# A change to a kernel

A Trainium2 kernel in raw Bass. Each change is traced through the code before it is run; then its result is given, and at the end why.

## The inputs

From the reference program:

~~~python
D_MODEL = 1024
BATCH = 1
SEQ = 512
DEPTH = 2
DEC_BATCH = 1
DEC_SEQ = 1024
PAST_LEN = 128
HEAD_DIM = 64
A_HEADS = 8
A_KV_HEADS = 2
A_GROUP = A_HEADS // A_KV_HEADS
WINDOW = 128
BLOCK = 128
N_BUCKETS = 32
MAX_DIST = 128
B_HEADS = 4
B_NOPE = 64
B_ROPE = 32
B_V = 64
Q_RANK = 192
KV_RANK = 128
ROPE_THETA = 10000.0
Q_BLOCK = 128
C_HEADS = 4
GRID_W = 64
KH_MAX = 8
KW = 16
A_W = A_HEADS * HEAD_DIM
A_KV_W = A_KV_HEADS * HEAD_DIM
B_W = B_HEADS * B_V
C_W = C_HEADS * HEAD_DIM
MIX_W = A_W + B_W + C_W
IN_SIZES = (A_W, A_KV_W, A_KV_W, A_W,
            Q_RANK, KV_RANK, B_ROPE, B_W,
            C_W, C_W, C_W, C_W)
IN_W = sum(IN_SIZES)
DEEPNORM_ALPHA = (2 * DEPTH) ** 0.25
DEEPNORM_BETA = (8 * DEPTH) ** -0.25
LN_EPS = 1e-5
RMS_EPS = 1e-6
NEG = -1e30
kernel_name = 'hybrid_parallel_heads_encoder'
_drawn_inputs = setup_inputs
def setup_inputs(seed: int = 0) -> dict:
    key = jax.random.key(seed)
    ks = jax.random.split(key, 20)
    f32 = jnp.float32
    nrm = lambda k, shape: jax.random.normal(k, shape, dtype=f32)
    col_scale = jnp.concatenate([
        jnp.full((n,), DEEPNORM_BETA if i in (2, 10) else 1.0, dtype=f32)
        for i, n in enumerate(IN_SIZES)])
    return {
        'x_prompt': nrm(ks[0], (BATCH, SEQ, D_MODEL)),
        'x_sample': nrm(ks[1], (DEC_BATCH, DEC_SEQ, D_MODEL)),
        'ln_in_g': 1.0 + 0.02 * nrm(ks[2], (D_MODEL,)),
        'ln_in_b': 0.02 * nrm(ks[3], (D_MODEL,)),
        't5_table': 0.1 * nrm(ks[4], (N_BUCKETS, A_HEADS)),
        'w_in': nrm(ks[5], (DEPTH, D_MODEL, IN_W)) * (D_MODEL ** -0.5) * col_scale,
        'w_uq': nrm(ks[6], (DEPTH, Q_RANK, B_HEADS * (B_NOPE + B_ROPE))) * (Q_RANK ** -0.5),
        'q_norm_g': 1.0 + 0.02 * nrm(ks[7], (DEPTH, Q_RANK)),
        'kv_norm_g': 1.0 + 0.02 * nrm(ks[8], (DEPTH, KV_RANK)),
        'w_uk': nrm(ks[9], (DEPTH, KV_RANK, B_HEADS * B_NOPE)) * (KV_RANK ** -0.5),
        'w_uv': nrm(ks[10], (DEPTH, KV_RANK, B_HEADS * B_V)) * (KV_RANK ** -0.5) * DEEPNORM_BETA,
        'sink': 0.5 * nrm(ks[11], (DEPTH, A_HEADS)),
        'rpb': 0.1 * nrm(ks[12], (DEPTH, C_HEADS, 2 * KH_MAX - 1, 2 * KW - 1)),
        'w_out': nrm(ks[13], (DEPTH, MIX_W, D_MODEL)) * (MIX_W ** -0.5) * DEEPNORM_BETA,
        'ln_g': 1.0 + 0.02 * nrm(ks[14], (DEPTH, D_MODEL)),
        'ln_b': 0.02 * nrm(ks[15], (DEPTH, D_MODEL)),
    }
def setup_inputs(seed=0):
    import zlib
    import numpy as np
    out = dict(_drawn_inputs(seed))
    spreads = {}
    factors = {'ln_in_g': 2.79,
     'ln_in_b': 2.975,
     't5_table': 8.0,
     'w_uq': 7.892,
     'q_norm_g': 8.0,
     'kv_norm_g': 8.0,
     'w_uk': 8.0,
     'w_uv': 6.987,
     'sink': 64.0,
     'rpb': 8.0,
     'w_out': 3.045}
    for name, (base, spread) in spreads.items():
        noise = np.random.default_rng([zlib.crc32(name.encode()), seed]).standard_normal(out[name].shape)
        drawn = base * np.exp(spread * noise) if base else spread * noise
        out[name] = __import__('jax').numpy.asarray(drawn.astype(out[name].dtype))
    for name, factor in factors.items():
        out[name] = (out[name] * factor).astype(out[name].dtype)
    return out
~~~

## The kernel

This version passes the check below. Parts that the changes do not touch are left out, as marked.

~~~python
from contextlib import ExitStack
import numpy as np
import concourse.bass as bass
from concourse import mybir
F32 = mybir.dt.float32
F32R = mybir.dt.float32r
BF16 = mybir.dt.bfloat16
ALU = mybir.AluOpType
ACT = mybir.ActivationFunctionType
AX = mybir.AxisListType
P = 128
DM = 1024
KC = DM // P
DEPTH = 2
SEQ_LEN = (512, 1024, 512, 1024)
RUNS = len(SEQ_LEN)
NTILES = tuple(n // P for n in SEQ_LEN)
TMAX = max(SEQ_LEN)
# ... lines 19 to 23 left out
A_HEADS, A_KV = 8, 2
WINDOW, N_BUCKETS, MAX_DIST = 128, 32, 128
B_HEADS, NOPE, ROPE, Q_RANK, KV_RANK = 4, 64, 32, 192, 128
BD = NOPE + ROPE
# ... lines 28 to 36 left out
UW = 256
# ... lines 38 to 48 left out
TOEP_OFF = (0, -8, -16)
TOEP_ROWS, TOEP_COLS = 23, 64
class Numbered:
    def __init__(self, keys):
        self.number = {k: i + 1 for i, k in enumerate(keys)}
        self.total = len(self.number)
    def __getitem__(self, key):
        return self.number[key]
# ... lines 57 to 63 left out
        if key[0] not in ("S", "PT"):
# ... lines 65 to 72 left out
def b_units(s):
    return [("B", qt, h) for qt in range(NTILES[s]) for h in range(B_HEADS)]
PHASES = ("AC", "B")
def ac_units(s):
    return a_units(s) + c_units(s)
def units_of(phase, s):
    return {"AC": ac_units, "B": b_units}[phase](s)
def key_tiles(u, s):
    if u[0] == "A":
        return min(u[1] + 2, NTILES[s]) - max(u[1] - 1, 0)
    if u[0] == "C":
        return 2 if NTILES[s] == 4 else 3
    return NTILES[s]
def halves_of(u, s):
    n = key_tiles(u, s)
    return [range(c, min(c + 4, n)) for c in range(0, n, 4)]
def halves_in_order(ph, s):
    U = units_of(ph, s)
    return [(u, hf) for j in range(0, len(U), 2) for hf in range(len(halves_of(U[j], s))) for u in U[j:j + 2]]
# ... lines 92 to 96 left out
def latent_order(s):
    NT = NTILES[s]
    return [x for t in range(NT + 2) for x in (("latT", t), ("bq", t - 2)) if 0 <= x[1] < NT]
def out_order(s):
    NT = NTILES[s]
    return [(u, t) for u in range(2) for t in range(NT)] + [(u, t + 2 - u) for t in range(NT + 1) for u in (2, 3)
                                                            if 0 <= t + 2 - u < NT]
# ... lines 104 to 133 stand in the diff
    (x_in, ln_in_g, ln_in_b, t5_table, w_in, w_uq, q_norm_g, kv_norm_g, w_uk, w_uv, sink, rpb,
     w_out, ln_g, ln_b, c_ident, c_onehot, c_pen, c_mask, c_cos, c_sin) = ins
    t5row = nc.dram_tensor("t5row", (A_HEADS, 512), F32, kind="Internal").ap()
    rpb_pad = nc.dram_tensor("rpb_pad", (DEPTH, C_HEADS, TOEP_ROWS, TOEP_COLS), F32, kind="Internal").ap()
    rpb_col = nc.dram_tensor("rpb_col", (DEPTH, C_HEADS, 3, 16, TOEP_ROWS, 32), F32, kind="Internal").ap()
# ... lines 139 to 141 left out
    def sb(name, shape, dt=F32, stack=None):
        return (stack or ctx).enter_context(nc.sbuf_tensor(name, shape, dt))
    def sem(name):
        return ctx.enter_context(nc.semaphore(name))
    with ctx:
# ... lines 147 to 159 left out
        w_stage = sb("w_stage", [P, 2, KC // 2, UW])
        cos = sb("cos", [P, NTMAX, 16])
        sin = sb("sin", [P, NTMAX, 16])
        biasA0 = sb("biasA0", [P, 2, 384])
        nsink = sb("nsink", [P, DEPTH * A_HEADS])
        sink_in = sb("sink_in", [P, DEPTH * A_HEADS])
        nmax = sb("nmax", [P, STAT_COLS])
        psums = sb("psums", [P, STAT_COLS])
        rinv = sb("rinv", [P, STAT_COLS])
# ... lines 169 to 181 left out
        with ExitStack() as st:
            pt_sb = sb("pt_sb", [P, 4, 512], F32, st)
            with ExitStack() as st2:
                biasA = sb("biasA", [P, 3, 2, 384], F32, st2)
                maskC = sb("maskC", [P, 12, 384], mybir.dt.uint16, st2)
# ... lines 187 to 192 stand in the diff
                wuv_sb = sb("wuv_sb", [P, 256], F32, st2)
                gq0 = sb("gq0", [P, 1], F32, st2)
                gq1 = sb("gq1", [P, 1], F32, st2)
                gkv = sb("gkv", [P, 1], F32, st2)
                pB = sb("pB", [P, 3, TMAX], F32, st2)
                cqT0, cqT1 = pB[:, 0, :], pB[:, 1, :]
                ckvT = sb("ckvT", [P, TMAX], F32, st2)
                vB = sb("vB", [P, NTMAX, 256], F32, st2)
                qB_lo = sb("qB_lo", [P, B_HEADS, TMAX], F32R, st2)
                qtok = sb("qtok", [P, NTMAX, B_HEADS * BD], F32, st2)
                rope_q = sb("rope_q", [P, 2, 4, B_HEADS * 16], F32, st2)
        onehot, pen = qkC[0:N_BUCKETS, 0, 0:512], qkC[0:A_HEADS, 0, 512:1024]
        t5_sb = qkC[0:N_BUCKETS, 1, 0:A_HEADS]
# ... lines 206 to 212 stand in the diff
        bank = [psum[:, b, :] for b in range(8)]
        S_WIDE = [(0, 1), (2, 3)]
        uses = BankUses()
        mm = [0]
        def take_mm(key):
            uses.take(key, mm[0] % 4)
            mm[0] += 1
        for s, NT in enumerate(NTILES):
# ... lines 221 to 223 left out
            for u in IN_UNITS:
# ... lines 225 to 227 left out
                else:
                    order = feature_order(s, u)
                    for n, (c, j) in enumerate(order):
                        if u == "cg" and n == len(order) - 1:
                            for i, a in enumerate(ac_units(s)[:EARLY]):
                                uses.take(("S", s, a, 0), i % 4)
# ... lines 234 to 238 left out
            for ph in PHASES:
# ... lines 240 to 251 left out
                U = units_of(ph, s)
# ... lines 253 to 270 left out
        unit_index = {}
        half_list = [[x for ph in PHASES for x in halves(s, ph)] for s in range(RUNS)]
        for s in range(RUNS):
            half_index.update({(s, x): n for n, x in enumerate(half_list[s])})
            unit_index.update({(s, x): n % STAT_COLS for n, x in enumerate(x for ph in PHASES for x in units_of(ph, s))})
        def copied_by_act(s, u, hf):
            return half_index[s, (u, hf)] % 2 == 0
        all_units = [(s, u) for s in range(RUNS) for ph in PHASES for u in units_of(ph, s)]
        all_groups = [(s, ph, g) for s in range(RUNS) for ph in PHASES for g in range(len(units_of(ph, s)) // 4)]
        bank_full = [sem(f"bank{b}_full") for b in range(8)]
        bank_free = [sem(f"bank{b}_free") for b in range(8)]
        xin_loaded = [sem(f"xin{i}_loaded") for i in range(NTMAX)]
        w_loaded = [sem(f"w_half{i}_loaded") for i in range(2)]
        w_hi_done = [sem(f"w_half{i}_high") for i in range(2)]
        w_split = [sem(f"w_half{i}_split") for i in range(2)]
        lat_done = sem("lat_done")
        b_hi_done = sem("b_hi_done")
        x_hi_done = sem("x_hi_done")
        silu_done = sem("silu_done")
        bt_ms, bt_sqrt, bt_scaled = sem("bt_ms"), sem("bt_sqrt"), sem("bt_scaled")
        rope_k_done, rope_q_done = sem("rope_k_done"), sem("rope_q_done")
        sink_loaded, mask_loaded = sem("sink_loaded"), sem("mask_loaded")
# ... lines 293 to 304 stand in the diff
        ln_gain, ln_last, pre_gain, pre_gb = sem("ln_gain"), sem("ln_last"), sem("pre_gain"), sem("pre_gb")
        dve_step, pool_step = sem("dve_step"), sem("pool_step")
        pre_const, pre_t5, pre_rpb = sem("pre_const"), sem("pre_t5"), sem("pre_rpb")
        ident_loaded = sem("ident_loaded")
        pre_x = [sem(f"pre_x{n}") for n in range(12)]
        pre_mm, pre_neg, pre_scr = sem("pre_mm"), sem("pre_neg"), sem("pre_scr")
        pre_y = [sem(f"pre_y{c}") for c in range(4)]
        pre_yp = sem("pre_yp")
        pre_ln = [sem("pre_ln_" + n) for n in ("stat", "sqrt", "coef", "norm", "out")]
        pre_mem = sem("pre_mem")
        pre_pool, biasA0_loaded, rpb_spread = sem("pre_pool"), sem("biasA0_loaded"), sem("rpb_spread")
        probs_no = Numbered(all_units)
# ... lines 317 to 323 stand in the diff
        sink_no = Numbered([(s, u) for s in range(RUNS) for u in a_units(s)])
        biasC_no = Numbered([(s, u) for s in range(RUNS) for u in c_units(s)])
        ln_no = Numbered([(s, t) for s in range(RUNS) for t in range(NTILES[s])])
        qtok_no = lat_no = ln_no
        b_hi_no = Numbered([x for s in range(RUNS) for x in [("latT", s, t) for t in range(NTILES[s])] +
# ... lines 329 to 338 left out
        def last_gate(s):
            c, j = feature_order(s, "cg")[-1]
            return gate_no[s, "cg", c, j]
        def weight_parts(i, hf):
            u, k = UNITS[i], slice(4 * hf, 4 * hf + 4)
            hi, lo = w_hi[:, i % 2, k, :], w_lo[:, i % 2, k, :]
            if u not in HEADS_MIXED:
                w = P if u == "ak" else UW
                return [(w_stage[:, hf, :, 0:w], hi[:, :, 0:w], lo[:, :, 0:w])]
            src = w_stage[:, hf, :, :].rearrange("p k (g h n) -> p k g h n", g=2, h=2)
            hi, lo = (x.rearrange("p k (h g n) -> p k h g n", g=2, h=2) for x in (hi, lo))
            return [(src[:, :, :, j, :], hi[:, :, j, :, :], lo[:, :, j, :, :]) for j in range(2)]
        def split_low(eng, s, i, hf):
            eng.wait_ge(w_hi_done[hf], split_no[s, UNITS[i]])
            for src, hi, lo in weight_parts(i, hf):
                last = eng.tensor_tensor(lo, src, hi.bitcast(F32), ALU.subtract)
            last.then_inc(w_split[hf], 1)
        def wait_full(eng, key):
            b, n, _ = uses[key]
            eng.wait_ge(bank_full[b], n + 1)
            return bank[b]
# ... lines 360 to 371 left out
        def reversed_keys(ap, k0, n):
            return ap[:, 383 - k0:(383 - k0 - n) if k0 + n < 384 else None:-1]
# ... lines 374 to 396 left out
        def b_prelude(pe, s, NT, products):
# ... lines 398 to 421 left out
            for t in range(NT):
                pe.wait_ge(rope_q_done, qtok_no[s, t])
                ps = wait_free(pe, ("bqT", s, t))
                for h in range(B_HEADS):
                    last = nc.tensor.transpose(ps[0:BD, h * P:(h + 1) * P], qtok[:, t, h * BD:(h + 1) * BD], ident[:, :])
                last.then_inc(full(("bqT", s, t)), 1)
# ... lines 428 to 431 left out
        def _(pe):
            def products(key, out, part, pairs):
                for n, (w, x) in enumerate(pairs):
                    last = nc.tensor.matmul(out, w, x, start=(n == 0 and part != 1), stop=(n == len(pairs) - 1 and part != 0))
                if part != 0:
                    last.then_inc(full(key), 1)
            def transposes(s, kind, t):
                for hf in range(2):
                    key = (kind, s, t, hf)
                    ps = wait_free(pe, key)
                    for j in range(4):
                        c = 4 * hf + j
                        last = nc.tensor.transpose(ps[:, j * P:(j + 1) * P], x_place[t][:, c * P:(c + 1) * P], ident[:, :])
                    last.then_inc(full(key), 1)
# ... lines 446 to 470 left out
            def score(s, i, u):
                ring = 2 if dense_wide(u[0], s) else 4
                if i >= ring:
                    old = units_of("B" if u[0] == "B" else "AC", s)[i - ring]
                    if u[0] == "B":
                        pe.wait_ge(probs_done, probs_no[s, old])
                    else:
                        pe.wait_ge(score_done, score_no[s, old])
                if u[0] == "B":
                    _, qt, h = u
                    for c in range(SEQ_LEN[s] // 512):
                        ps = wait_free(pe, ("S", s, u, c))
                        qh, ql = qB_hi[0:BD, h, q_tile(qt)], qB_lo[0:BD, h, q_tile(qt)]
                        kh, kl = kB_hi[0:BD, h, 512 * c:512 * (c + 1)], kB_lo[h // 2][0:BD, h % 2, 512 * c:512 * (c + 1)]
                        products(("S", s, u, c), ps[:, :], None, [(qh, kh), (qh, kl), (ql, kh)])
                    return
                ps = wait_free(pe, ("S", s, u, 0))
                n = key_tiles(u, s) * P
                if u[0] == "A":
                    _, qt, kv, t = u
                    rows = slice(64 * kv, 64 * kv + 64)
                    k0 = max(qt - 1, 0) * P
                    w, x = qA[rows, t, q_tile(qt)], kA[rows, k0:k0 + n]
                else:
                    _, h, w_ = u
                    rb, b = divmod(w_, 4)
                    rows = slice(64 * (h % 2), 64 * (h % 2) + 64)
# ... lines 498 to 500 left out
                nc.tensor.matmul(ps[:, 0:n], w, x, start=True, stop=True).then_inc(full(("S", s, u, 0)), 1)
            def wait_copied(s, half):
                if copied_by_act(s, *half):
                    pe.wait_ge(pt_act, pt_act_no[s, half])
                else:
                    pe.wait_ge(pt_dve, pt_dve_no[s, half])
# ... lines 507 to 514 stand in the diff
                        wait_copied(s, half_list[s][before])
                    for c in halves_of(u, s)[hf]:
                        last = nc.tensor.transpose(ps[:, (c % 4) * P:(c % 4 + 1) * P], src[:, c * P:(c + 1) * P], ident[:, :])
                    last.then_inc(full(("PT", s, u, hf)), 1)
            def value_tile(s, u, c):
                if u[0] == "A":
                    _, qt, kv, t = u
                    return hT[:, max(qt - 1, 0) + c, H_AV + 64 * kv:H_AV + 64 * kv + 64]
                if u[0] == "C":
# ... lines 524 to 527 left out
            def values(s, ph, j):
                okey = ("O", s, ph, j // 2)
# ... lines 530 to 532 left out
                pair = units_of(ph, s)[2 * j:2 * j + 2]
                nk = key_tiles(pair[0], s)
                cols = slice(P * (j % 2), P * (j % 2) + P)
                for hf, chunks in enumerate(halves_of(pair[0], s)):
                    for u in pair:
                        wait_copied(s, (u, hf))
                    for c in chunks:
                        for k, u in enumerate(pair):
# ... lines 541 to 549 stand in the diff
                    last = nc.tensor.transpose(bank[b][:, 256 + P * m:256 + P * m + P], rinv_wide[:, P * m:P * m + P], ident[:, :])
                last.then_inc(bank_full[b], 1)
            for s, NT in enumerate(NTILES):
                def x_tiles(tiles):
                    for t in tiles:
# ... lines 555 to 570 left out
                def first_scores(n):
                    if n == len(feature_order(s, "cg")) - 1:
                        for u in ("aq1", "ak"):
                            wait_read(pe, last_use(s, u))
                        for i in range(EARLY):
# ... lines 576 to 585 left out
                for ph in PHASES:
                    U = units_of(ph, s)
# ... lines 588 to 604 left out
                for n, t in out_order(s):
# ... lines 606 to 610 left out
                    if n == 0:
                        pe.wait_ge(o_split, 2 * ln_no[s, t] - 1)
                    for h in range(2):
                        if n == 0 and h == 1:
                            pe.wait_ge(o_split, 2 * ln_no[s, t])
# ... lines 616 to 620 left out
        def _(act):
            def norm_rows(sems, buf, k):
                act.wait_ge(sems[2], k + 1)
                nc.scalar.activation(buf, buf, ACT.Identity, bias=ln_nm[:, k % 12:k % 12 + 1], scale=ln_rs[:, k % 12:k % 12 + 1]).then_inc(sems[3], 1)
            def norm_sqrt(sems, k):
                act.wait_ge(sems[0], k + 1)
                nc.scalar.activation(ln_sd[:, k % 12:k % 12 + 1], ln_mv[:, k % 12, 1:2], ACT.Sqrt, bias=eps[:, 0:1]).then_inc(sems[1], 1)
# ... lines 628 to 643 left out
            def exp_unit(s, i, u):
                n = key_tiles(u, s) * P
                j = unit_index[s, u]
                act.wait_ge(score_done, score_no[s, u])
                if u[0] == "B":
                    if i >= 3:
                        old = units_of("B", s)[i - 3]
                        wait_full(act, ("PT", s, old, len(halves_of(old, s)) - 1))
                    nc.scalar.activation(pB[:, i % 3, 0:n].rearrange("p (b n) -> p b n", n=512), b_scores(s, i), ACT.Exp, bias=nmax[:, j:j + 1], scale=-1.0,
                                         accum_out=psums[:, j:j + 1]).then_inc(probs_done, 1)
                else:
# ... lines 655 to 661 stand in the diff
                    ps = wait_full(act, ("PT", s, u, hf))
                    n = len(halves_of(u, s)[hf]) * P
                    nc.scalar.activation(pt_sb[:, half_index[s, (u, hf)] % 4, 0:n], ps[:, 0:n], ACT.Copy).then_inc(pt_act, 1)
            layer_ln = (ln_stat, ln_sqrt, ln_coef, ln_norm)
            def norm_last_rows(s):
# ... lines 667 to 671 left out
            def split_high(s, i):
# ... lines 673 to 677 left out
                for hf in range(2):
                    pieces[hf] += weight_pieces(u, hf)
                    act.wait_ge(w_loaded[hf], 16 * pieces[hf])
                    for src, hi, _ in weight_parts(i, hf):
                        last = nc.scalar.activation(hi, src, ACT.Copy)
                    last.then_inc(w_hi_done[hf], 1)
            for s, NT in enumerate(NTILES):
# ... lines 685 to 698 left out
                for i, u in enumerate(IN_UNITS):
# ... lines 700 to 709 left out
                    if u in GATE_UNITS:
                        for c, j in feature_order(s, u):
# ... lines 712 to 717 left out
                            if g > 2:
                                act.wait_ge(silu_done, g - 2)
# ... lines 720 to 722 left out
                    elif u not in TOKEN_UNITS:
# ... lines 724 to 727 left out
                        for c, j in feature_order(s, u):
# ... lines 729 to 734 left out
                            src = ps
                            if u == "cq":
                                dst = dst.rearrange("p (w r x) -> p r w x", w=4, x=16)
                                src = ps.rearrange("p (r w x) -> p r w x", w=4, x=16)
                            nc.scalar.activation(dst, src, ACT.Copy, scale=scale).then_inc(free(key), 1)
# ... lines 740 to 750 left out
                for ph in PHASES:
                    U = units_of(ph, s)
# ... lines 753 to 776 left out
                                                 ACT.Copy).then_inc(b_hi_done, 1)
                    for i in range(len(U) + LAG_T):
                        if 0 <= i - LAG_T < len(U):
                            if dense_wide(ph, s):
                                for u in U[i // 2 * 2 - 2:i // 2 * 2]:
# ... lines 782 to 790 stand in the diff
                        k = slice(4 * h, 4 * h + 4)
                        nc.scalar.activation(x_hi[:, k, q_tile(t)], gT[:, k, q_tile(t)], ACT.Copy).then_inc(o_hi_done, 1)
                split_high(s, NU - 3)
                split_high(s, NU - 2)
# ... lines 795 to 799 left out
        def _(dve):
# ... lines 801 to 810 left out
            def norm_coef(sems, k):
                dve.wait_ge(sems[1], k + 1)
                link(nc.vector.reciprocal(ln_rs[:, k % 12:k % 12 + 1], ln_sd[:, k % 12:k % 12 + 1]))
                nc.vector.tensor_scalar(ln_nm[:, k % 12:k % 12 + 1], ln_mv[:, k % 12, 0:1], ln_rs[:, k % 12:k % 12 + 1], -1.0,
                                        ALU.mult, ALU.mult).then_inc(sems[2], 1)
            def norm_gain(norm, gain, buf, k, g):
                dve.wait_ge(norm, k + 1)
                nc.vector.tensor_tensor(buf, buf, g, ALU.mult).then_inc(gain, 1)
# ... lines 819 to 840 left out
            def low_part(s, t):
                for hf in range(2):
                    key = ("xT", s, t, hf)
                    dve.wait_ge(x_hi_done, xh_no[key])
                    c = slice(4 * hf, 4 * hf + 4)
                    nc.vector.tensor_tensor(x_lo[:, c, q_tile(t)], bank[uses[key][0]].rearrange("p (c n) -> p c n", c=4),
                                            x_hi[:, c, q_tile(t)].bitcast(F32), ALU.subtract).then_inc(free(key), 1)
            def bound_scores(s, i, u):
                n, j = key_tiles(u, s) * P, unit_index[s, u]
                if u[0] == "B":
                    for c in range(SEQ_LEN[s] // 512):
                        wait_full(dve, ("S", s, u, c))
                    nc.vector.tensor_reduce(nmax[:, j:j + 1], b_scores(s, i), AX.XY, ALU.min).then_inc(score_done, 1)
                    return
                ps = wait_full(dve, ("S", s, u, 0))
                if i >= P_SLOTS:
                    wait_full(dve, ("PT", s, units_of("AC", s)[i - P_SLOTS], 0))
                if u[0] == "A":
                    _, qt, kv, t = u
                    h = 4 * kv + t
# ... lines 861 to 872 stand in the diff
                if not copied_by_act(s, u, hf):
# ... lines 874 to 879 stand in the diff
                dve.wait_ge(probs_done, probs_no[s, u])
                nc.vector.reciprocal(rinv[:, j:j + 4], psums[:, j:j + 4]).then_inc(rinv_done, 1)
            def sub_tiles(ps, u, at):
                ap = ps[:, at:at + 256].rearrange("p (q n) -> p q n", q=2)
# ... lines 884 to 896 stand in the diff
                k, t = ln_no[s, NTILES[s] - 1] - 1, NTILES[s] - 1
                norm_coef((ln_stat, ln_sqrt, ln_coef), k)
                for back in (2, 1, 0):
                    norm_gain(ln_norm, ln_gain, z_place(t - back), k - back, qkC[:, 0, :])
            for s, NT in enumerate(NTILES):
# ... lines 902 to 908 left out
                if s == 0:
                    dve.wait_ge(pre_mm, 1)
                    nc.vector.scalar_tensor_tensor(out=t5_neg[:, :], in0=bank[3][0:A_HEADS, :], scalar=-1.0, in1=pen,
                                                   op0=ALU.mult, op1=ALU.add).then_inc(pre_neg, 1)
                    split_low(dve, s, 1, 1)
                    dve.wait_ge(pre_rpb, 16 * DEPTH * C_HEADS)
                    nc.vector.tensor_scalar(pad_neg[:, :, :], pad_sb, -1.0, None, ALU.mult).then_inc(pre_neg, 1)
                    dve.wait_ge(sink_loaded, 16 * DEPTH)
                    link(nc.vector.tensor_scalar(nsink[:, :], sink_in[:, :], -1.0, None, ALU.mult))
                for i, u in enumerate(IN_UNITS):
# ... lines 919 to 922 left out
                    if u in GATE_UNITS:
                        for c, j in feature_order(s, u):
# ... lines 925 to 934 left out
                            nc.vector.scalar_tensor_tensor(out=gate, in0=tanh_g[:, (g - 1) % 2, :], scalar=1.0, in1=gate,
                                                           op0=ALU.add, op1=ALU.mult).then_inc(silu_done, 1)
# ... lines 937 to 948 left out
                    if u == "tb":
# ... lines 950 to 952 left out
                        for t in range(NT):
                            for j, (c0, w) in enumerate(((0, Q_RANK), (BT_KV, KV_RANK))):
                                lat = hT[:, t, H_BT + c0:H_BT + c0 + w]
                                last = nc.vector.tensor_tensor_reduce(
# ... lines 957 to 960 left out
                        last.then_inc(bt_ms, 1)
                    if u == "tc":
# ... lines 963 to 970 left out
                        for t in range(NT):
                            for j, (c0, w) in enumerate(((0, Q_RANK), (BT_KV, KV_RANK))):
                                lat = hT[:, t, H_BT + c0:H_BT + c0 + w]
                                last = nc.vector.tensor_scalar(lat, lat, rms[:, 2, 2 * t + j:2 * t + j + 1], None, ALU.mult)
                        last.then_inc(bt_scaled, 1)
                for ph in PHASES:
                    U = units_of(ph, s)
                    if ph == "B":
                        for t in range(NT):
# ... lines 980 to 982 left out
                            src = bank[uses[key][0]][NOPE:BD, 3 * P:4 * P].unsqueeze(1).broadcast_to([ROPE, 2, P])
                            for k, lo in enumerate(kB_lo):
                                last = nc.vector.tensor_tensor(lo[NOPE:BD, :, q_tile(t)], src,
                                                               kB_hi[NOPE:BD, 2 * k:2 * k + 2, q_tile(t)].bitcast(F32), ALU.subtract)
                            last.then_inc(free(key), 1)
                        for h in range(B_HEADS):
                            for c in range(SEQ_LEN[s] // 512):
                                key = ("bk", s, h, c)
                                dve.wait_ge(b_hi_done, b_hi_no[key])
                                tok = slice(512 * c, 512 * (c + 1))
# ... lines 993 to 998 left out
                        for t in range(NT):
                            key = ("bqT", s, t)
                            dve.wait_ge(b_hi_done, b_hi_no[key])
                            nc.vector.tensor_tensor(qB_lo[0:BD, :, q_tile(t)],
# ... lines 1003 to 1023 stand in the diff
                        dve.wait_ge(o_hi_done, 2 * ln_no[s, t] - 1 + h)
                        nc.vector.tensor_tensor(x_lo[:, k, q_tile(t)], gT[:, k, q_tile(t)], x_hi[:, k, q_tile(t)].bitcast(F32),
                                                ALU.subtract).then_inc(o_split, 1)
                for n, t in out_order(s):
# ... lines 1028 to 1036 left out
                    nc.vector.scalar_tensor_tensor(out=z, in0=z, scalar=ALPHA, in1=ps[:, 0:UW], op0=ALU.mult,
# ... lines 1038 to 1047 left out
                if s == RUNS - 1:
                    norm_tail(s)
                    dve.wait_ge(ln_gain, ln_no[s, NT - 1])
                    last = z_place(NT - 1)
                    nc.vector.tensor_tensor(last, last, qkC[:, 1, :], ALU.add).then_inc(ln_last, 1)
        @block.gpsimd
        def _(pool):
# ... lines 1055 to 1075 left out
            def spread_rinv(s, ph, g):
                at = unit_index[s, units_of(ph, s)[4 * g]]
                pool.wait_ge(rinv_done, group_no[s, ph, g])
                if g:
                    wait_full(pool, ("O", s, ph, g - 1))
                nc.gpsimd.tensor_copy(rinv_wide[:, :].rearrange("p (u n) -> p u n", u=4),
                                      rinv[:, at:at + 4].unsqueeze(2).broadcast_to([P, 4, 64])).then_inc(rinv_spread, 1)
# ... lines 1083 to 1085 left out
            for s, NT in enumerate(NTILES):
# ... lines 1087 to 1100 left out
                U = units_of("AC", s)
                for hf in range(2):
                    pool.wait_ge(w_split[hf], split_no[s, "o0"])
                def sink_column(i):
                    _, _, kv, t = U[i]
# ... lines 1106 to 1112 stand in the diff
                    n = key_tiles(U[i], s) * P
                    slot = h // 2
                    first = len(a_units(s))
                    if i == first:
                        pool.wait_ge(mask_loaded, 16 * (s + 1))
                    if (i - first) % 8 == 0:
                        pool.wait_ge(toep_loaded[slot], 16 * (rb + 1 + tiles_of_runs(s) // 4))
                    if i >= first + 3:
# ... lines 1121 to 1139 stand in the diff
                bias_rows(s, range(NT - 1 if s == RUNS - 1 else NT - 3))
        @block.sync
        def _(sp):
            def spread(src, n):
                return bass.AP(src.tensor, src.offset, [[0, P], [1, n]])
            def load_input(n):
                src = x_in[0][0, n * P:(n + 1) * P, :] if n < 4 else x_in[1][0, (n - 4) * P:(n - 3) * P, :]
                sp.dma_start(pre_bufs[n], src).then_inc(pre_x[n], 16)
            wi = [w_in[l].rearrange("(k p) n -> p k n", p=P) for l in range(DEPTH)]
            wo = [w_out[l].rearrange("(k p) n -> p k n", p=P) for l in range(DEPTH)]
            def load_unit(s, i, hf):
# ... lines 1151 to 1153 left out
                k = slice(4 * hf, 4 * hf + 4)
                if u in TWO_PIECES:
                    for kv, c in enumerate(TWO_PIECES[u]):
                        sp.dma_start(w_stage[:, hf, :, P * kv:P * kv + P], wi[s // 2][:, k, c:c + P]).then_inc(w_loaded[hf], 16)
                    return
                if u[0] == "o":
                    cols = slice(UW * int(u[1]), UW * int(u[1]) + UW)
                    if hf == 0:
                        for kv in range(A_KV):
                            rows = w_out[s // 2][256 * kv:256 * kv + 256, cols].rearrange("(t n) c -> n t c", n=64)
                            sp.dma_start(w_stage[64 * kv:64 * kv + 64, hf, :, :], rows).then_inc(w_loaded[hf], 16)
                        return
                    src = wo[s // 2][:, k, cols]
                else:
                    c = FIRST_COL[u]
                    src = wi[s // 2][:, k, c:c + (P if u == "ak" else UW)]
                sp.dma_start(w_stage[:, hf, :, 0:src.shape[-1]], src).then_inc(w_loaded[hf], 16)
# ... lines 1171 to 1176 left out
            def spread_columns(layer, h):
                for ty in range(3):
                    src = rpb_pad[layer][h].rearrange("r c -> (r c)")
                    src = bass.AP(src.tensor, src.offset + 1 - TOEP_OFF[ty], [[1, 16], [TOEP_COLS, TOEP_ROWS], [1, 32]])
                    sp.dma_start(rpb_col[layer, h, ty], src).then_inc(rpb_spread, 16)
            def spread_rows(layer, h):
                for rt in range(2):
                    for ty in range(3):
                        base = ((layer * C_HEADS + h) * 3 + ty) * 16 * TOEP_ROWS * 32
                        src = bass.AP(rpb_col.tensor, base + (0, 4)[rt] * 32, [[32, 8], [TOEP_ROWS * 32, 16], [1, 384]])
                        sp.dma_start(rpb_tile[layer, rt, h, ty].rearrange("(r c) n -> r c n", c=16), src).then_inc(rpb_spread, 16)
            for s, NT in enumerate(NTILES):
                T = SEQ_LEN[s]
                layer = s // 2
                if s == 0:
# ... lines 1192 to 1200 left out
                    for dst, src in ((onehot, c_onehot), (pen, c_pen), (t5_sb, t5_table), (_all(cos), c_cos), (_all(sin), c_sin)):
                        sp.dma_start(dst, src).then_inc(pre_const, 16)
# ... lines 1203 to 1237 left out
                sp.dma_start(cv_dram[s, 0:T, :].rearrange("(t p) n -> p t n", p=P), hT[:, 0:NT, H_CV:H_CV + 256]).then_inc(cv_stored, 16)
# ... lines 1239 to 1244 left out
                sp.wait_ge(silu_done, last_gate(s))
# ... lines 1246 to 1263 left out
                for dst, src in ((wuq_sb[:, 0, :], wuq[0:P, :]), (wuq_sb[0:64, 1, :], wuq[P:Q_RANK, :]), (wuk_sb[:, :], w_uk[layer]),
                                 (wuv_sb[:, :], w_uv[layer]), (gq0[:, :], g[0:P].unsqueeze(1)), (gq1[0:64, :], g[P:Q_RANK].unsqueeze(1)),
                                 (gkv[:, :], kv_norm_g[layer].unsqueeze(1))):
                    sp.dma_start(dst, src).then_inc(bw_loaded, 16)
# ... lines 1268 to 1270 left out
                wait_full(sp, ("PT", s, units_of("AC", s)[-1], 0))
# ... lines 1272 to 1274 left out
                wait_full(sp, ("S", s, last_b, T // 512 - 1))
# ... lines 1276 to 1286 left out
                for t in range(NT):
                    if t == Z_IN_H:
                        sp.wait_ge(o_split, 2 * ln_no[s, NT - 1])
# ... lines 1290 to 1319 left out
    for s, T in enumerate(SEQ_LEN[:2]):
# ... lines 1321 to 1353 left out
~~~

## The check

Each version is built for the chip and then run in the instruction-level simulator with its race detector on. The run must end, and the outputs must be finite and agree with the reference within bounds. A version can fail by a data race, a semaphore race, a deadlock, NaN or inf, wrong values, a read of memory that it has not written, or a refusal by the build. The simulator fills memory that was never written with NaN and refuses most reads of bytes that still belong to an earlier tile.

## Change 1, to the kernel above

~~~diff
--- before.py
+++ after.py
@@ -104,30 +104,38 @@
 def pe_steps(ph, s):
     n = len(units_of(ph, s)) // 2
     steps = []
+    if ph == "AC":
+        for j in range(1, n + 2):
+            if EARLY <= 2 * j + 2 < 2 * n:
+                steps += [("S", 2 * j + 2), ("S", 2 * j + 3)]
+            if 0 <= j - 1 < n:
+                steps.append(("T", j - 1, 0))
+            if j - 2 >= 2 and (j - 2) % 2 == 0:
+                steps.append(("R", (j - 2) // 2 - 1))
+            if 0 <= j - 2 < n:
+                steps.append(("V", j - 2))
+        return steps + [("R", n // 2 - 1)]
     late = 1 if dense_wide(ph, s) else 2
     for j in range(n + late):
         if j < n:
             steps.append(("S", 2 * j))
-            if ph != "B":
-                steps.append(("S", 2 * j + 1))
         if 0 <= j - 1 < n:
             steps.append(("T", j - 1, 0))
-        if j - late >= 2 and (j - late) % 2 == 0:
-            steps.append(("R", (j - late) // 2 - 1))
-        if j < n and ph == "B":
+        if j < n:
             steps.append(("S", 2 * j + 1))
         if 0 <= j - 1 < n and late == 1:
             steps.append(("T", j - 1, 1))
         if 0 <= j - late < n:
             steps.append(("V", j - late))
-    return steps + [("R", n // 2 - 1)]
+    return steps
 def dense_wide(ph, s):
     return ph == "B" and SEQ_LEN[s] > 512
 def tiles_of_runs(s):
     return sum(NTILES[:s])
 LAG_T = 2
 EARLY = 4
-P_SLOTS = 5
+P_SLOTS = 6
+LEAD = 2
 Z_IN_H = NTMAX * H_W // DM
 STAT_COLS = 32
 def encoder_kernel(nc, ins, y_out):
@@ -187,6 +195,7 @@
                 toep = sb("toep", [P, 2, 6, 384], F32, st2)
                 biasC = sb("biasC", [P, 3, 384], F32, st2)
                 vwin = sb("vwin", [P, 16, 256], F32, st2)
+                pAC_last = sb("pAC_last", [P, 385], F32, st2)
             with ExitStack() as st2:
                 wuq_sb = sb("wuq_sb", [P, 2, B_HEADS * BD], F32, st2)
                 wuk_sb = sb("wuk_sb", [P, 256], F32, st2)
@@ -206,7 +215,9 @@
         pad_sb = qkC[0:C_HEADS * TOEP_ROWS, 1, 128:128 + DEPTH * TOEP_COLS].rearrange("p (l c) -> p l c", l=DEPTH)
         pre_g, pre_b = hflat[:, 3 * DM:4 * DM], hflat[:, 4 * DM:5 * DM]
         kB_lo = [w[:, 1].rearrange("p k n -> p (k n)").rearrange("p (h n) -> p h n", h=2) for w in (w_hi, w_lo)]
-        pAC = w_stage[:, :, :, :].rearrange("p h k n -> p (h k n)")[:, 0:P_SLOTS * 385].rearrange("p (u n) -> p u n", n=385)
+        pAC = w_stage[:, :, :, :].rearrange("p h k n -> p (h k n)")[:, 0:5 * 385].rearrange("p (u n) -> p u n", n=385)
+        def p_slot(i):
+            return pAC[:, i % P_SLOTS, :] if i % P_SLOTS < 5 else pAC_last[:, :]
         t5_neg = hT[0:A_HEADS, 0, 0:512]
         pad_neg = hT[0:C_HEADS * TOEP_ROWS, 1, 0:DEPTH * TOEP_COLS].rearrange("p (l c) -> p l c", l=DEPTH)
         psum = ctx.enter_context(nc.psum_tensor("psum", [P, 8, 512], F32))
@@ -293,12 +304,13 @@
         biasA_loaded = [sem(f"biasA{t}_loaded") for t in (1, 2, 3)]
         toep_loaded = [sem(f"toep{i}_loaded") for i in range(2)]
         cv_stored, vwin_loaded, bw_loaded = sem("cv_stored"), sem("vwin_loaded"), sem("bw_loaded")
+        inv_done, norm_done = sem("inv_done"), sem("norm_done")
         biasC_done, sink_put = sem("biasC_done"), sem("sink_put")
         score_done = sem("score_done")
         probs_done = sem("probs_done")
         pt_act, pt_dve = sem("pt_act"), sem("pt_dve")
         rinv_done, rinv_spread, gate_scaled = sem("rinv_done"), sem("rinv_spread"), sem("gate_scaled")
-        o_hi_done, o_split, values_done = sem("o_hi_done"), sem("o_split"), sem("values_done")
+        o_hi_done, o_split = sem("o_hi_done"), sem("o_split")
         lnp_loaded, y_stored = sem("lnp_loaded"), sem("y_stored")
         z_loaded = [sem(f"z{i}_loaded") for i in range(NTMAX)]
         ln_stat, ln_sqrt, ln_coef, ln_norm, ln_out = (sem("ln_" + n) for n in ("stat", "sqrt", "coef", "norm", "out"))
@@ -317,7 +329,9 @@
         score_no = probs_no
         pt_act_no = Numbered([(s, h) for s in range(RUNS) for ph in PHASES for h in halves(s, ph) if copied_by_act(s, *h)])
         pt_dve_no = Numbered([(s, h) for s in range(RUNS) for ph in PHASES for h in halves(s, ph) if not copied_by_act(s, *h)])
-        group_no = Numbered(all_groups)
+        group_no = Numbered([(s, ph, g) for s, ph, g in all_groups if units_of(ph, s)[4 * g][0] == "C"])
+        inv_no = Numbered([(s, u) for s, u in all_units if u[0] != "C"])
+        norm_no = Numbered([(s, u, hf) for s, u in all_units if u[0] != "C" for hf in range(len(halves_of(u, s)))])
         xh_no = Numbered([("xT", s, t, i) for s in range(RUNS) for t in range(NTILES[s]) for i in range(2)])
         split_no = Numbered([(s, u) for s in range(RUNS) for u in UNITS])
         gate_no = Numbered([(s, u, c, j) for s in range(RUNS) for u in GATE_UNITS for c, j in feature_order(s, u)])
@@ -507,8 +521,11 @@
             def transpose_probs(s, ph, j, hf):
                 for i in (2 * j, 2 * j + 1):
                     u = units_of(ph, s)[i]
-                    pe.wait_ge(probs_done, probs_no[s, u])
-                    src = pB[:, i % 3, :] if ph == "B" else pAC[:, i % P_SLOTS, :]
+                    if u[0] == "C":
+                        pe.wait_ge(probs_done, probs_no[s, u])
+                    else:
+                        pe.wait_ge(norm_done, norm_no[s, u, hf])
+                    src = pB[:, i % 3, :] if ph == "B" else p_slot(i)
                     ps = wait_free(pe, ("PT", s, u, hf))
                     before = half_index[s, (u, hf)] - 2
                     if before >= 0:
@@ -541,9 +558,11 @@
                             slot = half_index[s, (u, hf)] % 4
                             last = nc.tensor.matmul(bank[b][64 * k:64 * k + 64, cols], value_tile(s, u, c),
                                                     pt_sb[:, slot, (c % 4) * P:(c % 4 + 1) * P], start=(c == 0), stop=(c == nk - 1))
-                if ph == "B" and 2 * j + 2 == len(units_of(ph, s)):
-                    last.then_inc(values_done, 1)
+                if pair[0][0] != "C" and j % 2:
+                    last.then_inc(bank_full[b], 1)
             def spread_sums(s, ph, g):
+                if units_of(ph, s)[4 * g][0] != "C":
+                    return
                 b = uses["O", s, ph, g][0]
                 pe.wait_ge(rinv_spread, group_no[s, ph, g])
                 for m in range(2):
@@ -655,7 +674,7 @@
                     m = n + 1 if u[0] == "A" else n
                     if u[0] == "A":
                         act.wait_ge(sink_put, sink_no[s, u])
-                    nc.scalar.activation(pAC[:, i % P_SLOTS, 0:m], pAC[:, i % P_SLOTS, 0:m], ACT.Exp, bias=nmax[:, j:j + 1],
+                    nc.scalar.activation(p_slot(i)[:, 0:m], p_slot(i)[:, 0:m], ACT.Exp, bias=nmax[:, j:j + 1],
                                          scale=-1.0, accum_out=psums[:, j:j + 1]).then_inc(probs_done, 1)
             def pt_copy(s, u, hf):
                 if copied_by_act(s, u, hf):
@@ -782,9 +801,10 @@
                                     pt_copy(s, u, i % 2)
                             else:
                                 pt_copy(s, U[i - LAG_T], 0)
-                        if (EARLY if ph == "AC" else 0) <= i < len(U):
-                            exp_unit(s, i, U[i])
-                act.wait_ge(values_done, s + 1)
+                        k = i + LEAD if ph == "AC" else i
+                        if (EARLY if ph == "AC" else 0) <= k < len(U):
+                            exp_unit(s, k, U[k])
+                wait_full(act, ("O", s, "B", NT - 1))
                 for t in range(NT):
                     wait_read(act, ("O", s, "B", t))
                     for h in range(2):
@@ -861,12 +881,12 @@
                     k0 = P if qt == 0 else 0
                     if t and qt == 0 and kv == 0:
                         dve.wait_ge(biasA_loaded[t - 1], 16 * (s + 1))
-                    nc.vector.tensor_tensor_reduce(out=pAC[:, i % P_SLOTS, 0:n], in0=ps[:, 0:n], in1=reversed_keys(biasA[:, t - 1, kv, :] if t else biasA0[:, kv, :], k0, n),
+                    nc.vector.tensor_tensor_reduce(out=p_slot(i)[:, 0:n], in0=ps[:, 0:n], in1=reversed_keys(biasA[:, t - 1, kv, :] if t else biasA0[:, kv, :], k0, n),
                                                    scale=1.0, scalar=nsink[:, A_HEADS * (s // 2) + h:A_HEADS * (s // 2) + h + 1], op0=ALU.add, op1=ALU.min,
                                                    accum_out=nmax[:, j:j + 1]).then_inc(score_done, 1)
                 else:
                     dve.wait_ge(biasC_done, biasC_no[s, u])
-                    nc.vector.tensor_tensor_reduce(out=pAC[:, i % P_SLOTS, 0:n], in0=ps[:, 0:n], in1=biasC[:, i % 3, 0:n],
+                    nc.vector.tensor_tensor_reduce(out=p_slot(i)[:, 0:n], in0=ps[:, 0:n], in1=biasC[:, i % 3, 0:n],
                                                    scale=1.0, scalar=3e38, op0=ALU.add, op1=ALU.min,
                                                    accum_out=nmax[:, j:j + 1]).then_inc(score_done, 1)
             def pt_copy(s, u, hf):
@@ -874,6 +894,10 @@
                     ps = wait_full(dve, ("PT", s, u, hf))
                     n = len(halves_of(u, s)[hf]) * P
                     nc.vector.tensor_copy(pt_sb[:, half_index[s, (u, hf)] % 4, 0:n], ps[:, 0:n]).then_inc(pt_dve, 1)
+            def unit_inverse(s, u):
+                j = unit_index[s, u]
+                dve.wait_ge(probs_done, probs_no[s, u])
+                nc.vector.reciprocal(rinv[:, j:j + 1], psums[:, j:j + 1]).then_inc(inv_done, 1)
             def group_rinv(s, ph, g):
                 u = units_of(ph, s)[4 * g + 3]
                 j = unit_index[s, u] - 3
@@ -884,13 +908,16 @@
                 return ap.rearrange("p q (r c) -> p q r c", c=16) if u[0] == "C" else ap
             def group_scale(s, ph, g):
                 ps = wait_full(dve, ("O", s, ph, g))
-                if g == 0:
-                    dve.wait_ge(silu_done, last_gate(s))
                 dst = gate_slice(s, ph, g)
                 nc.vector.tensor_tensor(dst, sub_tiles(ps, units_of(ph, s)[4 * g], 256), dst, ALU.mult).then_inc(gate_scaled, 1)
             def group_out(s, ph, g):
-                dve.wait_ge(gate_scaled, group_no[s, ph, g])
                 key = ("O", s, ph, g)
+                if units_of(ph, s)[4 * g][0] == "C":
+                    dve.wait_ge(gate_scaled, group_no[s, ph, g])
+                else:
+                    wait_full(dve, key)
+                    if g == 0:
+                        dve.wait_ge(silu_done, last_gate(s))
                 dst = gate_slice(s, ph, g)
                 nc.vector.tensor_tensor(dst, sub_tiles(bank[uses[key][0]], units_of(ph, s)[4 * g], 0), dst, ALU.mult).then_inc(free(key), 1)
             def norm_tail(s):
@@ -1003,21 +1030,26 @@
                                                     bank[uses[key][0]][0:BD, :].rearrange("p (h n) -> p h n", h=4),
                                                     qB_hi[0:BD, :, q_tile(t)].bitcast(F32), ALU.subtract).then_inc(free(key), 1)
                     lag = 8 if dense_wide(ph, s) else 10
-                    for i in range(len(U) + lag - 2):
-                        if (EARLY if ph == "AC" else 0) <= i < len(U):
-                            bound_scores(s, i, U[i])
+                    for i in range(-1 if ph == "AC" else 0, len(U) + lag - 2):
+                        k = i + LEAD if ph == "AC" else i
+                        if (EARLY if ph == "AC" else 0) <= k < len(U):
+                            bound_scores(s, k, U[k])
+                        if 0 <= k - 1 < len(U) and U[k - 1][0] != "C":
+                            unit_inverse(s, U[k - 1])
                         if 0 <= i - LAG_T < len(U):
                             if dense_wide(ph, s):
                                 for u in U[i // 2 * 2 - 2:i // 2 * 2]:
                                     pt_copy(s, u, i % 2)
                             else:
                                 pt_copy(s, U[i - LAG_T], 0)
-                        if i >= 5 and (i - 5) % 4 == 0 and i - 5 < len(U):
+                        if i >= 5 and (i - 5) % 4 == 0 and i - 5 < len(U) and U[i - 5][0] == "C":
                             group_rinv(s, ph, (i - 5) // 4)
-                        if i >= lag and (i - lag) % 4 == 0 and i - lag < len(U):
+                        if i >= lag and (i - lag) % 4 == 0 and i - lag < len(U) and U[i - lag][0] == "C":
                             group_scale(s, ph, (i - lag) // 4)
-                        if i > lag and (i - lag) % 4 == 1 and i - lag - 1 < len(U):
+                        if i > lag and (i - lag) % 4 == 1 and i - lag - 1 < len(U) and U[i - lag - 1][0] == "C":
                             group_out(s, ph, (i - lag) // 4)
+                        if i >= lag - 2 and (i - lag + 2) % 4 == 0 and i - lag + 2 < len(U) and U[i - lag + 2][0] != "C":
+                            group_out(s, ph, (i - lag + 2) // 4)
                 for t in range(NT):
                     for h in range(2):
                         k = slice(4 * h, 4 * h + 4)
@@ -1106,7 +1138,7 @@
                     n, h = key_tiles(U[i], s) * P, A_HEADS * (s // 2) + 4 * kv + t
                     if i >= P_SLOTS:
                         wait_full(pool, ("PT", s, U[i - P_SLOTS], 0))
-                    nc.gpsimd.tensor_copy(pAC[:, i % P_SLOTS, n:n + 1], nsink[:, h:h + 1]).then_inc(sink_put, 1)
+                    nc.gpsimd.tensor_copy(p_slot(i)[:, n:n + 1], nsink[:, h:h + 1]).then_inc(sink_put, 1)
                 def window_bias(i):
                     _, h, w = U[i]
                     rb, b = divmod(w, 4)
@@ -1121,19 +1153,30 @@
                         pool.wait_ge(score_done, score_no[s, U[i - 3]])
                     nc.gpsimd.tensor_tensor(biasC[:, i % 3, 0:n], maskC[:, 4 * (s % 2) + w, 0:n].bitcast(BF16),
                                             reversed_keys(toep[:, slot, 3 * (h % 2) + WIN_TYPE[b], :], 0, n), ALU.add).then_inc(biasC_done, 1)
-                for i in range(-2, len(U) + 3):
-                    if i >= 6 and (i - 6) % 4 == 0:
-                        spread_rinv(s, "AC", (i - 6) // 4)
-                    if i + 2 < len(U):
-                        (sink_column if U[i + 2][0] == "A" else window_bias)(i + 2)
+                def normalise(u, p, hf, n):
+                    j = unit_index[s, u]
+                    pool.wait_ge(inv_done, inv_no[s, u])
+                    cols = slice(512 * hf, 512 * hf + n)
+                    nc.gpsimd.tensor_scalar(p[:, cols], p[:, cols], rinv[:, j:j + 1], None, ALU.mult).then_inc(norm_done, 1)
+                for i in range(EARLY):
+                    sink_column(i)
+                for i in range(LEAD, len(U) + 5):
+                    if EARLY <= i < len(U):
+                        (sink_column if U[i][0] == "A" else window_bias)(i)
+                    k = i - LEAD
+                    if 0 <= k < len(U) and U[k][0] == "A":
+                        normalise(U[k], p_slot(k), 0, key_tiles(U[k], s) * P)
+                    if i >= 8 and (i - 8) % 4 == 0 and U[i - 8][0] == "C":
+                        spread_rinv(s, "AC", (i - 8) // 4)
                 for t in range(NT):
                     wait_read(pool, ("bq", s, t))
                     q = qtok[:, t, :].rearrange("p (h n) -> p h n", h=4)
                     c, sn = (a[:, t, :].unsqueeze(1).broadcast_to([P, 4, 16]) for a in (cos, sin))
                     tmp = [rope_q[:, t % 2, k, :].rearrange("p (h n) -> p h n", h=4) for k in range(4)]
                     rotate((q[:, :, NOPE:NOPE + 16], q[:, :, NOPE + 16:BD]), c, sn, tmp, rope_q_done)
-                for g in range(len(b_units(s)) // 4):
-                    spread_rinv(s, "B", g)
+                for i, u in enumerate(b_units(s)):
+                    for hf in range(len(halves_of(u, s))):
+                        normalise(u, pB[:, i % 3, :], hf, 512)
                 for i in range(len(IN_UNITS) + 1, NU):
                     split_low(pool, s, i, 0)
                 pool.wait_ge(lnp_loaded, 32 * (s + 1))
~~~

### Trace

1. Hunks in order.
 - `pe_steps`: own AC schedule, with scores two pairs ahead; B loses its R steps. `P_SLOTS` 5 to 6, `LEAD = 2`.
 - `pAC_last` [P, 385] in the first inner stack; `p_slot(i)` picks it for slot 5.
 - Semaphores `inv_done` and `norm_done` come, `values_done` goes. `group_no` numbers C groups only; `inv_no`, `norm_no` are new.
 - PE: transposes of A and B wait `norm_done`; `values` raises `bank_full` for A and B; `spread_sums` handles C only.
 - ACT: exp uses `p_slot` and runs two units ahead in AC; the phase end waits on the last O key.
 - DVE: `unit_inverse`, a one-step `group_out` for A and B, `bound_scores` two ahead.
 - Pool: `normalise` in place, `sink_column` for 0..3 up front, `spread_rinv` for C only.

2. `pAC_last` space. First inner stack: biasA 9216, maskC 9216, toep 18432, biasC 4608, vwin 16384, so 57856, plus 1540 makes 59396 bytes. Second: 3072+1024+1024+12+12288+4096+8192+16384+12288+2048 = 60428. The second is larger already, so the peak does not grow. The five old slots take 1925 of w_stage's 2048 elements.

3. Does the new overlay race? `pAC_last` lies at about 57856..59396, over the tail of `qtok` tile 7 and the start of `rope_q`. Within a run, Pool touches `rope_q` after `wait_read(pool, ("bq", s, t))`. The bq product should follow the AC phase on PE, since `qtok` already overlays `vwin`, which C values read; the placing lines are left out. PE matmuls complete in program order by the Trainium skill's TensorE page, so slot 5's transposes are then done. In the next run DVE writes slot 5 after `wait_full(dve, ("S", ...))`, and PE waited `rope_q_done` long before. Pool's `sink_column(5)` comes after `inv_done` waits that descend from the same PE work. Ordered.

4. O bank counting. Each O key needs one increment. A and B: `if pair[0][0] != "C" and j % 2` fires once per group, on its second pair. C: `spread_sums` increments once and A/B return early. A unit counts are 32 or 64, so no group mixes kinds. The last B group has key NT-1, and its increment sits on the instruction that carried `values_done`. The counts agree.

5. C's semaphores. `rinv_done`, `rinv_spread` and `gate_scaled` are raised only for C groups, and `group_no` holds only C groups. AC R steps: at j = 4, R0; at j = n, R(n/2-2); the return adds R(n/2-1). Pool reaches i = 4g+8; for the last group that is len+4, inside `range(LEAD, len(U) + 5)`. DVE reaches scale at len+6 and out at len+7, inside len+8. All C groups are served. `rinv_wide` reuse still waits for O of g-1, whose transposes or later matmuls come after the previous readers.

6. First trips of AC. PE: S4, S5, T0, S6, S7, T1, V0, S8, S9, T2, V1. DVE starts at i = -1 with `unit_inverse(0)`, then 1 and 2; at i = 2 it does bound(4), inverse(3). Pool puts sinks 0..3, then normalises 0 and 1, then sink 4 and norm 2, sink 5 and norm 3. ACT at i = 2 copies PT(0), then exp(4). DVE at i = 3 waits exp(4), which needs T0, norm(0) and sink_put(4); sink 4 needs inverses 0 and 1 only. Does anything close a ring? No: exps 0..3 need sinks that Pool places before its first `inv_done` wait.

7. Middle trip, A. DVE iteration i: bound(i+2) needs S(i+2) and PT(i-4); inverse(i+1) needs exp(i+1), which, where ACT copies unit i-3, follows ACT's copy of PT(i-3). That PT needs norm(i-3), hence inverse(i-3) from DVE iteration i-4, and S no later than S(i+2), which waits `score_done` of i-2. Pool's sink(i) waits PT(i-6). `group_out(g)` at i = 4g+8 waits V(2g+1) at PE j = 2g+3, before S(4g+10), which DVE has already consumed. Every arrow points back.

8. Crossing to C and C's middle. Bound(i+2) needs `biasC_done` from Pool iteration i+2; before it Pool needs inverse(i-1), made at DVE iteration i-2. R(g) at j = 2g+4 needs Pool iteration 4g+8, whose `rinv_done` is from DVE iteration 4g+5, while DVE group_scale is at 4g+10. Window bias 4g+8 needs `score_done` 4g+5, from iteration 4g+3. If O alternates over two banks, V(2g+2) needs group_out(g-1), at 4g+7 for C or 4g+4 for A. The O bank assignment is left out. No cycle.

9. Slots of `p_slot`. DVE writes slot k%6 after PT(k-6) is full, and Pool writes the sink column under the same wait. PT waited `norm_done`, so Pool's in-place write is over as well. The sink sits at column n, at most 384, in a width of 385, and `normalise` covers 0..n-1. `psums` includes the sink, as the softmax needs. pt_sb's ring of four: V(m-2) still precedes T(m) on PE. Closed.

10. B, dense. Pool emits hf 0 then 1 per unit, and `norm_no` is built in that order; each half is 512 wide, matching 8 or 4 key tiles. DVE iteration 2m-1: bound needs S(2m-1), issued after T(m-2, 0), which needs norm(2m-3) and inverse(2m-3), made in iteration 2m-2 before that iteration's copies. That inverse waits exp(2m-3), which needs PT(2m-6, 1). `group_out` at i = 4g+6 needs V(2g+1), whose hf-1 copies ran at 4g+5. The last inverse is at i = len, inside len+6; the last group_out is at len+2. With lag 10 it is len+4 < len+8. pB slot reuse: exp(i) waits PT(i-3), last half. Hf-1 normalisation beside hf-0 transposes touches disjoint columns.

11. Cross-engine visibility. Pool waits only `inv_done` before touching ACT's probabilities, but the reciprocal that raises it runs after DVE's `probs_done` wait, so the chain reaches ACT. Each of `inv_done` and `norm_done` has one raising engine. A `rinv` column of an A or B unit is reused 32 units later, after a PE score issued behind the transpose that waited the norm.

12. Dropped waits and operands. `group_scale` loses its `silu_done` wait, but DVE takes it in `group_out` of A's group 0. Output times gate happens once for A/B, with 1/sum already in the probabilities; the values are equal apart from rounding. Pool's `tensor_scalar` reads SBUF only, with a [P, 1] SBUF scalar. Removed names could linger in lines left out, as could the bank order in 253 to 270; the printed lines show no conflict.

13. Weighing: no fault found. The riskiest new access is Pool's in-place multiply of `p_slot(k)` and `pB`; it is closed by `pool.wait_ge(inv_done, inv_no[s, u])` before and `pe.wait_ge(norm_done, norm_no[s, u, hf])` after. Next is the `pAC_last` overlay on `rope_q`, ordered through PE. The forecast is a pass; what risk remains lies in the lines left out.

Verdict before the run: it passes the check (chance of passing: 84 in 100).

### Result

The version passed the check. It also gave the right result on a Trainium2 chip.

## Why change 1 passed

A near version deadlocked:

~~~text
DeadlockException: Deadlock detected!
simulate(): machine quiescent with 25 timeline(s) still parked — deadlock:
  core 0 I-1300: parked on SemWait { wait: SyncWait { sync_type: semaphore, id: 156, ant_name: Some("pt_dve"), wait_mode: sem_ge_imm, wait_value: Some(18), wait_reg: None }, receive_overhead_ns: 29 }
  core 0 I-14476: parked on SemWait { wait: SyncWait { sync_type: semaphore, id: 153, ant_name: Some("score_done"), wait_mode: sem_ge_imm, wait_value: Some(40), wait_reg: None }, receive_overhead_ns: 8 }
[cut]
~~~

From that version to this one:

~~~diff
--- before.py
+++ after.py
@@ -1161,13 +1161,12 @@
                 for i in range(EARLY):
                     sink_column(i)
-                for i in range(LEAD, len(U)):
-                    if i >= EARLY:
+                for i in range(LEAD, len(U) + 5):
+                    if EARLY <= i < len(U):
                         (sink_column if U[i][0] == "A" else window_bias)(i)
                     k = i - LEAD
-                    if k >= 0 and U[k][0] == "A":
+                    if 0 <= k < len(U) and U[k][0] == "A":
                         normalise(U[k], p_slot(k), 0, key_tiles(U[k], s) * P)
-                    if i >= 6 and (i - 6) % 4 == 0 and U[i - 6][0] == "C":
-                        spread_rinv(s, "AC", (i - 6) // 4)
-                spread_rinv(s, "AC", len(U) // 4 - 1)
+                    if i >= 8 and (i - 8) % 4 == 0 and U[i - 8][0] == "C":
+                        spread_rinv(s, "AC", (i - 8) // 4)
                 for t in range(NT):
                     wait_read(pool, ("bq", s, t))
~~~

The tight spot is Pool's C-group spread, `if i >= 8 and (i - 8) % 4 == 0 and U[i - 8][0] == "C"`. For group g it runs at Pool iteration 4g+8 and waits `rinv_done`, raised by `group_rinv` at DVE iteration 4g+5. That DVE iteration first calls `bound_scores` for unit 4g+7, which waits `biasC_done` for 4g+7. Pool has emitted that bias one iteration earlier, so the waits point back.

The near version spread at 4g+6. Pool then waited for `rinv_done` while the bias of 4g+7 stood behind that wait in its own queue, and DVE waited for that bias: a ring.

The message fits. A run of 512 has 32 A units, so the first C group is g = 8. Pool stops at i = 38, before the bias of unit 39, and DVE stops in `bound_scores` of unit 39, whose `score_done` number is 40: the value in the message. DVE's copy of unit 35 comes later in the same iteration, 37. It is the 18th odd half, matching `pt_dve` 18. The parked waits are likely ACT's for the score and PE's for the copy; the message names no engine. The rule, that a queue cannot pass its own blocked wait, comes with the code's order and the message.

The trace in hindsight. The forecast was right. Step 8 decided it: bound(i+2) needs Pool iteration i+2, and `rinv_done` for g comes from DVE iteration 4g+5, so the bias needed is at Pool iteration 4g+7, ahead of the spread at 4g+8. The step gives both halves but does not join them, and step 13 ranks the in-place multiply and the overlay above this one-iteration margin. Step 3 rests on unprinted placing of the bq products and step 8 on the unprinted O banks; step 12 leaves open lingering names. The pass settles these for the checker, and the correct chip result agrees.

To carry over. When one engine's scores move ahead of the units whose sums it inverts, recount in-order queues that wait on each other: the spread must come after the last bias that the raising engine waits for ahead of the increment of its semaphore.
